# A change to a kernel

A Trainium2 kernel in Tile for eight cores. Each change is traced through the code before it is run; then its result is given, and at the end why.

## The inputs

From the reference program:

~~~python
D_MODEL = 1024
BATCH = 1
SEQ = 1024
DEPTH = 1
N_META = 16
GRID_W = 64
M_HEADS = 4
M_DV = 256
M_DK = 128
M_INNER = M_HEADS * M_DV
M_CONV = 3
M_CHUNK = 64
NA_HEADS = 8
NA_DH = 64
NA_INNER = NA_HEADS * NA_DH
NA_WIN_H_MAX = 8
NA_WIN_W = 16
NA_SEG_W = NA_WIN_W
NA_REGION_W = 2 * NA_WIN_W
N_BRANCH = 2
D_FF = 4 * D_MODEL
EPS = 1e-6
NEG_LOG_GATE = -1e9
OFF_MX = 0
OFF_MO = OFF_MX + M_INNER
OFF_MG = OFF_MO + M_INNER
OFF_Q = OFF_MG + 4 * M_HEADS
OFF_K = OFF_Q + NA_INNER
OFF_V = OFF_K + NA_INNER
OFF_G = OFF_V + NA_INNER
D_IN_PROJ = OFF_G + N_BRANCH * D_MODEL
kernel_name = "hybrid_mlstm_natten_block"
_first_inputs = setup_float32
_narrow_inputs = setup_float32
~~~

The reference program's inputs, by name, type and shape, before any split over the cores:

~~~text
x: bfloat16 [1, 1024, 1024]
meta_tokens: bfloat16 [16, 1024]
norm1_g: bfloat16 [1024]
w_in: bfloat16 [1024, 5648]
mlstm_conv_w: bfloat16 [3, 1, 1024]
mlstm_conv_b: bfloat16 [1024]
mlstm_wq: bfloat16 [4, 256, 128]
mlstm_wk: bfloat16 [4, 256, 128]
mlstm_gate_b: bfloat16 [4, 4]
mlstm_norm_g: bfloat16 [4, 256]
mlstm_skip: bfloat16 [1024]
na_q_norm_g: bfloat16 [64]
na_k_norm_g: bfloat16 [64]
na_rpb: bfloat16 [8, 15, 31]
na_meta_bias: bfloat16 [8, 16]
w_branch_a: bfloat16 [1024, 1024]
w_branch_b: bfloat16 [512, 1024]
w_out: bfloat16 [1024, 1024]
norm2_g: bfloat16 [1024]
w_ff1: bfloat16 [1024, 4096]
w_ff2: bfloat16 [4096, 1024]
~~~

## The kernel

This version passes the check below. Parts that the changes do not touch are left out, as marked.

~~~python
import numpy as np
import ml_dtypes
import concourse.bass as bass
import concourse.tile as tile
from concourse import mybir
from contextlib import ExitStack
BF = mybir.dt.bfloat16
F32 = mybir.dt.float32
ACT = mybir.ActivationFunctionType
ALU = mybir.AluOpType
AX = mybir.AxisListType
NEG = -1.0e30
RG = [list(range(8))]
# ... lines 14 to 45 left out
C_ID, C_TF, C_TB, C_CM, C_FL, C_MP, C_END = 0, 128, 256, 384, 448, 450, 452
def kernel(tc: tile.TileContext, ins: dict, outs: list) -> None:
# ... lines 48 to 50 left out
    jj = pid % 2
# ... lines 52 to 58 left out
    with ExitStack() as es:
        P0 = es.enter_context(tc.sbuf_pool(name="P", bufs=1))
        WP = es.enter_context(tc.sbuf_pool(name="WP", bufs=11))
# ... lines 62 to 64 left out
        ps2 = es.enter_context(tc.psum_pool(name="ps2", bufs=1))
        P = fe.enter_context(tc.sbuf_pool(name="PF", bufs=1))
        T1 = fe.enter_context(tc.sbuf_pool(name="T1", bufs=1))
        T2 = fe.enter_context(tc.sbuf_pool(name="T2", bufs=2))
        def bank(dt=F32):
            return ps1.tile([128, 2048 // (4 if dt == F32 else 2)], dt, name="bk", tag="bk")
        def gbank():
            return psg.tile([128, 512], F32, name="gk", tag="gk")
# ... lines 73 to 78 left out
        identB = cb[:, 0:128]
        revB = cb[:, 128:256]
        big = lambda shape: WP.tile(list(shape), BF, name="wbig", tag="wbig")
# ... lines 82 to 101 left out
        mbB = P.tile([128, 16], BF, name="mbB")
# ... lines 103 to 106 left out
        w_xm, w_o = w_xo[:, 0], w_xo[:, 1]
        nc.sync.dma_start(out=w_xm, in_=w_in[:, :, bass.ds(hh * 256, 256)])
        nc.sync.dma_start(out=tz[:, :], in_=rpad[:])
        ct = P0.tile([128, C_END], F32, name="ct")
        nc.sync.dma_start(out=ct[:], in_=ctab[:, :])
        nc.sync.dma_start(out=w_o, in_=w_in[:, :, bass.ds(hh * 256 + OFF_O, 256)])
        wq = P.tile([128, 2, 128], BF, name="wq")
        wk = P.tile([128, 2, 128], BF, name="wk")
        nc.sync.dma_start(out=wq[:], in_=ins["mlstm_wq"].rearrange("h (c p) d -> p (h c) d", p=128))
        nc.sync.dma_start(out=wk[:], in_=ins["mlstm_wk"].rearrange("h (c p) d -> p (h c) d", p=128))
        B2 = P.tile([128, 14, 64], BF, name="B2")
# ... lines 118 to 133 left out
        onesF = P.tile([128, 128], F32, name="onesF")
# ... lines 135 to 138 left out
        wbv = ins["w_branch_b"].rearrange("(k p) n -> p k n", p=128)
        wov = ins["w_out"].rearrange("(k p) n -> p k n", p=128)
        w1v = ins["w_ff1"].rearrange("(k p) n -> p k n", p=128)
        w2v = ins["w_ff2"].rearrange("(k p) n -> p k n", p=128)
        def wload(pool, src, shape=(128, 8, 512), **kw):
            t = pool.tile(list(shape), BF, **(kw or dict(name="wbig", tag="wbig")))
            nc.sync.dma_start(out=t[:], in_=src)
            return t
        xTt = [big((128, 4, 1024)) for _ in range(2)]
        xTk = lambda k, sl: xTt[k // 4][:, k % 4, sl]
        wg = [wload(WP, w_in[:, :, OFF_G + i * 512:OFF_G + (i + 1) * 512]) for i in range(4)]
        wa = [wload(WP, wav[:, :, i * 512:(i + 1) * 512]) for i in range(2)]
        identF = ct[:, C_ID:C_ID + 128]
# ... lines 152 to 156 left out
        def rsqrt_act(dst, src, scale, bias, pp=128):
# ... lines 158 to 196 left out
        kT = P.tile([64, 1040], BF, name="kT")
        vna = P.tile([128, 8, 64], BF, name="vna")
        vmx = P.tile([16, 64], BF, name="vmx")
        vhalf = P.tile([80, 4, 64], BF, name="vhalf")
        G = P.tile([128, 9, 4], F32, name="G")
# ... lines 202 to 204 left out
        LF = P.tile([128, 64], F32, name="LF")
        LI = P.tile([128, 64], F32, name="LI")
        LP = P.tile([128, 64], F32, name="LP")
# ... lines 208 to 210 left out
        def post_a(pq, nt, pp, ep, nm):
            sq = T2.tile([128, 2, 128], F32, name="sqq")
# ... lines 213 to 223 left out
        def post_b(pq, nt, pp, sv, nm):
            qk = P.tile([128, nt, 128], BF, name=f"qk{nm}", tag="qk" if nt == 1 else f"qk{nm % 2}")
            nc.vector.tensor_tensor(out=qk[0:pp, 0:nt, :].rearrange("p t (g d) -> p t g d", d=64),
                                    in0=pq[0:pp, 0:nt, 0:128].rearrange("p t (g d) -> p t g d", d=64),
                                    in1=sv.rearrange("p (t g) -> p t g", g=2).unsqueeze(3).to_broadcast([pp, nt, 2, 64]), op=ALU.mult)
            return qk
        pqs = {}
        def tm_mm(u):
            pq = gbank()
            pq3 = pq[:, 0:392].rearrange("p (t n) -> p t n", t=2)
            for t in range(2):
                o0 = (2 * u + t) * 128
# ... lines 236 to 247 left out
        def tm_b(u):
            pqs[u] = post_b(pqs[u], 2, 128, svs[u], u)
        def tm_tr(u):
            qk = pqs[u]
            ptk = bank(BF)
            for t in range(2):
                nc.tensor.transpose(ptk[0:64, t * 128:(t + 1) * 128], qk[:, t, 0:64], identB)
                nc.tensor.transpose(ptk[0:64, 256 + t * 128:256 + (t + 1) * 128], qk[:, t, 64:128], identB)
            nc.scalar.activation(qT[:, u * 256:(u + 1) * 256].rearrange("p (b c) -> p b c", c=64)[:, :, ::-1],
                                 ptk[0:64, 0:256].rearrange("p (b c) -> p b c", c=64), ACT.Copy, scale=gqs[:])
            nc.vector.tensor_scalar(kT[:, 16 + u * 256:16 + (u + 1) * 256], ptk[0:64, 256:512], V(21, 64), None, op0=ALU.mult)
# ... lines 259 to 265 left out
        nc.vector.tensor_copy(w_tm[:, :, 192:196], w16[:].rearrange("p k (g h) -> p k g h", h=4)[:, :, :, bass.ds(hh, 1)].rearrange("p k g h -> p k (g h)"))
        tm_mm(0)
        tm_a(0)
        j1 = T2.tile([128, 1024], BF, name="sqa", tag="cva")
# ... lines 270 to 276 left out
        tm_b(0)
# ... lines 278 to 280 left out
        tm_b(1)
        nc.vector.tensor_scalar(xsm[:], xsm[:], rss[:], None, op0=ALU.mult)
        ptv = bank(BF)
        nc.tensor.transpose(ptv[:, 0:22], vrow[:], identB[0:22, 0:22])
        vf = P0.tile([128, 22], F32, name="vf")
        nc.vector.tensor_copy(vf[:], ptv[:, 0:22])
        V = lambda c, p=128: vf[0:p, c:c + 1]
        gqs = P.tile([64, 1], F32, name="gqs")
        nc.vector.tensor_scalar(gqs[:], V(20, 64), 0.125, None, op0=ALU.mult)
        tm_tr(0)
        x_sq(4)
        x_sq(5)
        pts = bank(BF)
        for k in range(8):
            nc.tensor.transpose(pts[:, k * 18:(k + 1) * 18], xsm[:, k * 128:(k + 1) * 128], identB[0:18, 0:18])
        nc.vector.tensor_tensor(out=xsT[:], in0=pts[:, 0:144].rearrange("p (k t) -> p k t", t=18),
# ... lines 297 to 302 stand in the diff
        dgw = P.tile([128, 6, 128], BF, name="dgw")
        for w in range(6):
            nc.vector.tensor_scalar(dgw[:, w, :], identB, V(8 + w), None, op0=ALU.mult)
        tm_mm(3)
        tm_a(2)
        rso = P.tile([128, 4], F32, name="rso")
        nc.vector.tensor_copy(rso[:], rsx[:, bass.ds(jj * 4, 4)])
        rsD = T1.tile([128, 4, 128], F32, name="rsD", tag="cvt")
        nc.vector.tensor_tensor(out=rsD[:], in0=identF.unsqueeze(1).to_broadcast([128, 4, 128]), in1=rso[:].unsqueeze(2).to_broadcast([128, 4, 128]), op=ALU.mult)
        xms = P.tile([128, 2, 21], BF, name="xms")
        xmT = P.tile([128, 2, 514], BF, name="xmT")
        nc.gpsimd.memset(xms[:], 0.0)
        pqm = bank()
        pqm3 = pqm[:, 0:196].rearrange("p (t n) -> p t n", t=1)
        for k in range(8):
            nc.tensor.matmul(pqm[0:16, 0:196], lhsT=xsT[:, k, 0:16], rhs=w_tm[:, k, :], start=(k == 0), stop=(k == 7))
        pvm = bank()
        for k in range(8):
            nc.tensor.matmul(pvm[64:80, 0:64], lhsT=xsT[:, k, 0:16], rhs=w_tm[:, k, 128:192], start=(k == 0), stop=(k == 7))
        pms = bank()
        for c in range(2):
            for k in range(8):
                nc.tensor.matmul(pms[:, c * 18:(c + 1) * 18], lhsT=w_xm[:, k, c * 128:(c + 1) * 128], rhs=xsT[:, k, :], start=(k == 0), stop=(k == 7))
        tm_g(2)
        nc.vector.tensor_copy(G[0:16, 0, :], pqm[0:16, 192:196])
        tm_g(3)
        nc.vector.tensor_tensor(out=G[:], in0=G[:], in1=gbB[:].unsqueeze(1).to_broadcast([128, 9, 4]), op=ALU.add)
        gt = P.tile([128, 9, 2], F32, name="gt")
        gf = G[:].rearrange("p t (d g) -> p t d g", g=2)[:, :, :, 1]
        gi = G[:].rearrange("p t (d g) -> p t d g", g=2)[:, :, :, 0]
# ... lines 333 to 338 stand in the diff
        nc.vector.tensor_copy(xms[:, :, 1:19], pms[:, 0:36].rearrange("p (c t) -> p c t", c=2))
        nc.gpsimd.tensor_copy(xmT[:, :, 0:1], xms[:, :, bass.ds(jj * 2 + 16, 1)])
        nc.gpsimd.tensor_copy(xmT[:, :, 513:514], xms[:, :, bass.ds(jj * 2 + 18, 1)])
        nc.vector.tensor_copy(vhalf[64:80, :, :], pvm[64:80, 0:64].unsqueeze(1).to_broadcast([16, 4, 64]))
        prs = ps2.tile([128, 1024], F32, name="pS", tag="pS")[:, 0:512]
        nc.tensor.matmul(prs, lhsT=onesF[:], rhs=rsD[:].rearrange("p a b -> p (a b)"), start=True, stop=True)
        rsB = P.tile([128, 512], F32, name="rsB")
        nc.scalar.activation(rsB[:], prs, ACT.Copy)
        xq = P0.tile([128, 8, 128], BF, name="xq")
        xqr = P.tile([128, 128], F32, name="xqr")
# ... lines 349 to 366 stand in the diff
        ms_ctx.enter_context(tc.manual_schedule(engines={mybir.EngineType.PE, mybir.EngineType.Activation, mybir.EngineType.DVE}))
        gT = P0.tile([128, 16, 128], BF, name="gT")
        ob = P0.tile([128, 8, 64], BF, name="ob")
        nst = {}
        def na1(u):
            r = 2 * u
            r0 = min(max(r - 4, 0), 8)
            nk = 576 if r in (4, 6, 8, 10) else 512
            n = nk + 16
            pS = ps2.tile([128, 1024], F32, name="pS", tag="pS")
            ql = qT[:, u * 128:(u + 1) * 128]
            nc.tensor.matmul(pS[:, 0:512], lhsT=ql, rhs=kT[:, 16 + r0 * 64:16 + r0 * 64 + 512], start=True, stop=True)
            if nk == 576:
                nc.tensor.matmul(pS[:, 512:576], lhsT=ql, rhs=kT[:, 16 + r0 * 64 + 512:16 + r0 * 64 + 576], start=True, stop=True)
            nc.tensor.matmul(pS[:, nk:n], lhsT=ql, rhs=kT[:, 0:16], start=True, stop=True)
            nst[u] = (pS, r0, nk, n)
        def na1b(u):
            r = 2 * u
            pS, r0, nk, n = nst[u]
            sc = T2.tile([128, 592], F32, name="sc")
            mx = T2.tile([128, 1], F32, name="mx")
# ... lines 388 to 399 stand in the diff
            m = n - 512
# ... lines 401 to 407 stand in the diff
            po = bank()
            for b in range(4):
                nc.tensor.matmul(po[:, 0:64], lhsT=pTs[:, b * 128:(b + 1) * 128], rhs=vna[:, r0 // 2 + b, :], start=(b == 0), stop=False)
            vl = vhalf[0:m, u - 2, :] if nk == 576 else vmx[:]
# ... lines 412 to 458 stand in the diff
            nc.vector.tensor_tensor(out=t[:], in0=pmt[:], in1=rsB[:], op=ALU.mult)
            nc.scalar.activation(oT[:, c, :], t[:], ACT.Tanh, scale=0.5)
        xo = P.tile([128, 2, 512], BF, name="xo")
        xmm = P.tile([128, 2, 16], BF, name="xmm")
        def conv_mm(src, c, n):
            pc = bank()
            for w in range(3):
                nc.tensor.matmul(pc[:, 0:n], lhsT=dgw[:, 2 * w + c, :], rhs=src[:, c, w:w + n], start=(w == 0), stop=(w == 2))
            a1 = T2.tile([128, 512], F32, name="cva", tag="cva")
            nc.vector.tensor_scalar(a1[:, 0:n], pc[:, 0:n], V(14 + c), None, op0=ALU.add)
            th = T1.tile([128, 512], F32, name="cvt", tag="cvt")
            nc.scalar.activation(th[:, 0:n], a1[:, 0:n], ACT.Tanh, scale=0.5)
# ... lines 471 to 513 stand in the diff
        nc.vector.tensor_copy(bnd[:, 2:3], carB[:, bass.ds(jj * 31 + 5, 1)])
        gsel = P.tile([128, 6], F32, name="gsel")
        nc.vector.tensor_scalar(gsel[:, 0:4], ac[:, bass.ds(jj * 36 + 1, 4)], bnd[:, 2:3], None, op0=ALU.subtract)
# ... lines 517 to 619 stand in the diff
            return psS
        def s_w(i, psS):
            for d in range(2):
                lo, hi = (i * 128, 512) if d == 0 else (0, (i + 1) * 128)
                t = Et[d][:, i, lo:hi]
                nc.vector.tensor_tensor(out=t, in0=psS[:, lo:hi], in1=t, op=ALU.mult)
        hT = P.tile([128, 2, 512], BF, name="hT")
        mst = {}
        def m1(tb):
            tsl = slice(tb * 128, (tb + 1) * 128)
            pns = []
            for d in range(2):
                pn = gbank()
                srcs = range(0, tb + 1) if d == 0 else range(tb, 4)
                for i in srcs:
                    nc.tensor.matmul(pn[:, 0:257], lhsT=Et[d][:, i, tsl], rhs=vv[:, i, :], start=(i == srcs[0]), stop=False)
                nc.tensor.matmul(pn[:, 0:257], lhsT=qw[d][:, tsl], rhs=CC[d][:], start=False, stop=True)
                pns.append(pn)
            mst[tb] = pns
        def m1b(tb):
            pns = mst[tb]
            h = T2.tile([128, 256], F32, name="hcur")
            dn = T2.tile([128, 2], F32, name="dn")
            for d in range(2):
                nc.scalar.activation(dn[:, d:d + 1], pns[d][:, 256:257], ACT.Abs)
# ... lines 645 to 654 stand in the diff
            nc.gpsimd.tensor_scalar(hss[:], hss[:], 1.0 / 256, 1e-6, op0=ALU.mult, op1=ALU.add)
            powm(hss[:], 1)
            mst[tb] = (h, hss)
        def m2b(tb):
            h, hss = mst[tb]
            hn = T2.tile([128, 256], BF, name="hn")
            nc.vector.tensor_scalar(hn[:], h[:], hss[:], None, op0=ALU.mult)
            mst[tb] = hn
        def m3(tb):
            hn = mst[tb]
            pth = bank(BF)
# ... lines 666 to 755 stand in the diff
        W2 = es.enter_context(tc.sbuf_pool(name="W2", bufs=1, reuse_waits="tile"))
        x_own = W2.tile([128, 1024], BF, name="x_own")
        nc.scalar.dma_start(out=x_own[:], in_=x[bass.ds(pid * 128, 128), :])
        w1 += [wload(WP, w1v[:, :, i * 512:(i + 1) * 512]) for i in range(2, 6)]
        w1 += [wload(W2, w1v[:, :, i * 512:(i + 1) * 512], name=f"w1_{i}") for i in range(6, 8)]
        ya = W2.tile([128, 4, 256], BF, name="ya")
        nc.vector.tensor_copy(ya[:], rA[:].rearrange("p (h j) f -> p h j f", j=2)[:, :, bass.ds(jd, 1), :].rearrange("p h j f -> p h (j f)"))
        mixT = W2.tile([128, 8, 128], BF, name="mixT")
        ta_ = []
        for i in range(2):
            paa = bank()
# ... lines 767 to 770 left out
            nc.vector.scalar_tensor_tensor(out=t[:], in0=gT[:, i * 4:4 + i * 4, :].rearrange("p n t -> p (n t)"), scalar=1.0, in1=paa[:], op0=ALU.add, op1=ALU.mult)
            ta_.append(t)
        pyb = bank()
        for k in range(4):
            nc.tensor.matmul(pyb[:, k * 128:(k + 1) * 128], lhsT=rB[:, 2 * k:2 * k + 2, :].rearrange("p a b -> p (a b)"), rhs=revB, start=True, stop=True)
        ybT = W2.tile([128, 4, 128], BF, name="ybT")
        nc.vector.tensor_copy(ybT[:].rearrange("p a b -> p (a b)"), pyb[:])
        for i in range(2):
            pbb = bank()
            for n in range(4):
                for k in range(4):
                    nc.tensor.matmul(pbb[:, n * 128:(n + 1) * 128], lhsT=wb[:, k, i * 512 + n * 128:i * 512 + (n + 1) * 128], rhs=ybT[:, k, :], start=(k == 0), stop=(k == 3))
            tb_ = T3.tile([128, 512], F32, name="tmpb")
            nc.vector.scalar_tensor_tensor(out=tb_[:], in0=gT[:, 8 + i * 4:12 + i * 4, :].rearrange("p n t -> p (n t)"), scalar=1.0, in1=pbb[:], op0=ALU.add, op1=ALU.mult)
            nc.vector.tensor_tensor(out=mixT[:, i * 4:(i + 1) * 4, :].rearrange("p n t -> p (n t)"), in0=ta_[i][:], in1=tb_[:], op=ALU.add)
        w2 = {}
        w2s = lambda q, s: w2v[:, s * 16:(s + 1) * 16, q * 256:(q + 1) * 256]
        for i, (q, s) in enumerate([(q, s) for q in range(4) for s in range(2)]):
            if i < 5:
                w2[q, s] = wload(W2, w2s(q, s), (128, 16, 256), name=f"w2_{i}")
# ... lines 791 to 797 left out
        for i in range(2):
            sl = slice(i * 512, (i + 1) * 512)
# ... lines 800 to 823 left out
        of = W2.tile([128, 4, 256], BF, name="of")
        with tc.collective(replica_groups=RG, shared_outs=rO, sems=4) as cc:
            incs = []
            for q in range(4):
# ... lines 828 to 831 left out
                inc = cc.remote_dma_broadcast_einops(rO[q], of[:, q, :], remote_sem=cc.sems[q], repeat="R p f -> S p R f")
                cc.wait_inc(cc.sems[q], inc, acquire=[rO[q]])
        for q in range(4):
            nc.scalar.dma_start(out=out[:, q * 256:(q + 1) * 256].rearrange("(r p) f -> p r f", p=128), in_=rO[q])
~~~

## The check

Each version is built for the chip and then run in the instruction-level simulator with its race detector on. The run must end, and the outputs must be finite and agree with the reference within bounds. A version can fail by a data race, a semaphore race, a deadlock, NaN or inf, wrong values, a read of memory that it has not written, or a refusal by the build. The simulator fills memory that was never written with NaN and refuses most reads of bytes that still belong to an earlier tile. Tile gives a tile its slot at its first write; tiles of one tag take their slots in the order in which the code first writes them, while other ready work may be reordered; a deadlock over slots is found when the kernel is built.

## Change 1, to the kernel above

~~~diff
--- before.py
+++ after.py
@@ -297,6 +297,16 @@
                                 in1=g1[:].unsqueeze(2).to_broadcast([128, 8, 18]), op=ALU.mult)
         x_sq(6)
         x_sq(7)
+        cm = ct[:, C_CM:C_CM + 64]
+        BT = {}
+        def bt_make(r, s0, nr):
+            t = P.tile([128, nr * 64 + 16], BF, name=f"bt{r}")
+            nc.gpsimd.tensor_tensor(out=t[:, 0:nr * 64].rearrange("p (a b) -> p a b", b=64), in0=B2[:, s0 - 2:s0 - 2 + nr, :],
+                                    in1=cm.unsqueeze(1).to_broadcast([128, nr, 64]), op=ALU.add)
+            nc.gpsimd.tensor_copy(t[:, nr * 64:], mbB[:])
+            BT[r] = t
+        bt_make(0, 8, 8)
+        bt_make(2, 6, 8)
         x_stats(1)
         tm_mm(2)
         tm_tr(1)
@@ -333,6 +343,12 @@
         nc.scalar.activation(gt[:], gf, ACT.Abs)
         nc.scalar.activation(gt[:], gt[:], ACT.Exp, scale=-1.0)
         nc.scalar.activation(gt[:], gt[:], ACT.Ln, bias=1.0)
+        bt_make(4, 4, 9)
+        nc.gpsimd.memset(BT[4][0:64, 512:576], NEG)
+        nc.gpsimd.memset(BT[4][64:128, 0:64], NEG)
+        for r in (6, 8, 10):
+            BT[r] = BT[4]
+        bt_make(12, 4, 8)
         tm_a(3)
         svm = post_a(pqm3, 1, 16, None, "m")
         tm_b(2)
@@ -349,18 +365,7 @@
         nc.gpsimd.tensor_copy(xqr[:], rsB[:].rearrange("p (a b) -> p a b", b=128)[:, bass.ds(pid % 4, 1), :].rearrange("p a b -> p (a b)"))
         for e in range(2):
             nc.gpsimd.tensor_tensor(out=xq[:, 4 * e:4 * e + 4, :], in0=xTt[e][:, :, bass.ds(pid * 128, 128)], in1=xqr[:].unsqueeze(1).to_broadcast([128, 4, 128]), op=ALU.mult)
-        cm = ct[:, C_CM:C_CM + 64]
-        BT = {}
-        for r, s0, nr in ((0, 8, 8), (2, 6, 8), (4, 4, 9), (12, 4, 8), (14, 2, 8)):
-            t = P.tile([128, nr * 64 + 16], BF, name=f"bt{r}")
-            nc.gpsimd.tensor_tensor(out=t[:, 0:nr * 64].rearrange("p (a b) -> p a b", b=64), in0=B2[:, s0 - 2:s0 - 2 + nr, :],
-                                    in1=cm.unsqueeze(1).to_broadcast([128, nr, 64]), op=ALU.add)
-            nc.gpsimd.tensor_copy(t[:, nr * 64:], mbB[:])
-            BT[r] = t
-        nc.gpsimd.memset(BT[4][0:64, 512:576], NEG)
-        nc.gpsimd.memset(BT[4][64:128, 0:64], NEG)
-        for r in (6, 8, 10):
-            BT[r] = BT[4]
+        bt_make(14, 2, 8)
         for n in range(4):
             nc.gpsimd.tensor_copy(vhalf[0:64, n, :], vna[0:64, 4 + n, :])
         ms_ctx.close()
@@ -388,12 +393,11 @@
             nc.vector.tensor_tensor_reduce(out=sc[:, 0:n], in0=pS[:, 0:n], in1=BT[r][:], scale=1.0, scalar=-3.0e38, op0=ALU.add, op1=ALU.max, accum_out=mx[:])
             nc.vector.tensor_scalar(mx[:], mx[:], -1.0, None, op0=ALU.mult)
             pr = T2.tile([128, 592], BF, name="pr")
-            rs = T2.tile([128, 1], F32, name="rs")
+            rs = P.tile([128, 1], F32, name=f"rs{u}")
             nc.scalar.activation(pr[:, 0:n], sc[:, 0:n], ACT.Exp, bias=mx[:], accum_out=rs[:])
             nst[u] = (pr, rs, r0, nk, n)
         def na2(u):
             pr, rs, r0, nk, n = nst[u]
-            nc.vector.reciprocal(rs[:], rs[:])
             pT = bank(BF)
             for b in range(4):
                 nc.tensor.transpose(pT[:, b * 128:(b + 1) * 128], pr[:, b * 128:(b + 1) * 128], identB)
@@ -401,7 +405,8 @@
             nc.tensor.transpose(pT[0:m, 512:640], pr[:, 512:n], identB)
             pTs = T2.tile([128, 640], BF, name="pTs")
             nc.vector.tensor_copy(pTs[:, 0:512], pT[:, 0:512])
-            nc.scalar.activation(pTs[0:m, 512:640], pT[0:m, 512:640], ACT.Copy)
+            nc.vector.tensor_copy(pTs[0:m, 512:640], pT[0:m, 512:640])
+            nc.vector.reciprocal(rs[:], rs[:])
             nst[u] = (pTs, rs, r0, nk, m)
         def na3(u):
             pTs, rs, r0, nk, m = nst[u]
@@ -412,47 +417,15 @@
             nc.tensor.matmul(po[:, 0:64], lhsT=pTs[0:m, 512:640], rhs=vl, start=False, stop=True)
             nc.scalar.activation(ob[:, u, :], po[:, 0:64], ACT.Copy, scale=rs[:])
         def gates(i):
-            pg = ps2.tile([128, 1024], F32, name="pS", tag="pS") if i < 4 else bank()
+            pg = bank()
             for n in range(2):
                 nn = 2 * i + n
                 for k in range(8):
                     nc.tensor.matmul(pg[:, n * 128:(n + 1) * 128], lhsT=wg[nn // 4][:, k, (nn % 4) * 128:(nn % 4 + 1) * 128], rhs=xq[:, k, :], start=(k == 0), stop=(k == 7))
             nc.scalar.activation(gT[:, 2 * i:2 * i + 2, :], pg[:, 0:256].rearrange("p (n t) -> p n t", n=2), ACT.Tanh, scale=0.5)
-        def xm_mm(c):
-            pmt = bank()
-            for k in range(8):
-                nc.tensor.matmul(pmt[:], lhsT=w_xm[:, k, c * 128:(c + 1) * 128], rhs=xTk(k, bass.ds(jj * 512, 512)), start=(k == 0), stop=(k == 7))
-            return pmt
-        pm0 = xm_mm(0)
-        nc.vector.tensor_copy(LI[:].rearrange("p (d t) -> p t d", d=2)[:, 1:9, :], gi[:, 1:9, :])
-        nc.vector.tensor_tensor(out=LI[:, 0:1], in0=gi[:, 0:1, 0], in1=ct[:, C_MP:C_MP + 1], op=ALU.add)
-        nc.vector.scalar_tensor_tensor(out=LF[:].rearrange("p (d t) -> p t d", d=2)[:, 1:9, :], in0=gf[:, 1:9, :], scalar=0.0, in1=gt[:, 1:9, :], op0=ALU.min, op1=ALU.subtract)
-        nc.vector.scalar_tensor_tensor(out=LF[0:16, 0:1], in0=gf[0:16, 0:1, 0], scalar=0.0, in1=gt[0:16, 0:1, 0], op0=ALU.min, op1=ALU.subtract)
-        cs = P.tile([128, 64], F32, name="cs")
-        nc.vector.tensor_tensor_scan(out=LP[:, 1:10], data0=LF[:, 0:9], data1=LF[:, 0:9], initial=0.0, op0=ALU.add, op1=ALU.bypass)
-        nc.vector.tensor_tensor_scan(out=cs[:, 0:9], data0=LF[:, 32:41], data1=LF[:, 32:41], initial=0.0, op0=ALU.add, op1=ALU.bypass)
-        nc.vector.tensor_scalar(LP[:, 32:41], cs[:, 0:9], cs[:, 8:9], -1.0, op0=ALU.subtract, op1=ALU.mult)
-        tm_tr(2)
-        pb = gbank()
-        for d, tri in ((0, C_TF), (1, C_TB)):
-            nc.tensor.matmul(pb[:, d * 32:(d + 1) * 32], lhsT=ct[:, tri:tri + 128], rhs=LF[:, d * 32:(d + 1) * 32], start=True, stop=False)
-            nc.tensor.matmul(pb[:, d * 32:(d + 1) * 32], lhsT=onesF[:], rhs=LP[:, d * 32:(d + 1) * 32], start=False, stop=True)
-        nc.vector.tensor_tensor(out=xmT[:, 0, 1:513], in0=pm0[:], in1=rsB[:], op=ALU.mult)
-        pm1 = xm_mm(1)
-        ac = P.tile([128, 64], F32, name="ac")
-        nc.vector.tensor_tensor(out=ac[:], in0=LI[:], in1=pb[:, 0:64], op=ALU.subtract)
-        bc = P.tile([128, 64], F32, name="bc")
-        nc.scalar.activation(bc[:], pb[:, 0:64], ACT.Copy)
-        tm_b(3)
-        qkm = post_b(pqm3, 1, 16, svm, "m")
-        nc.vector.tensor_copy(vmx[:], pqm[0:16, 128:192])
-        gates(0)
-        nc.vector.tensor_tensor(out=xmT[:, 1, 1:513], in0=pm1[:], in1=rsB[:], op=ALU.mult)
-        def o_mm(c):
-            pmt = bank()
-            for k in range(8):
-                nc.tensor.matmul(pmt[:], lhsT=w_o[:, k, c * 128:(c + 1) * 128], rhs=xTk(k, bass.ds(jj * 512, 512)), start=(k == 0), stop=(k == 7))
-            return pmt
+        def mm8(pmt, w, c, k0, k1):
+            for k in range(k0, k1):
+                nc.tensor.matmul(pmt[:], lhsT=w[:, k, c * 128:(c + 1) * 128], rhs=xTk(k, bass.ds(jj * 512, 512)), start=(k == 0), stop=(k == 7))
         oT = P.tile([128, 2, 512], BF, name="oT")
         def o_post(c, pmt):
             t = T2.tile([128, 512], F32, name="cva", tag="cva")
@@ -471,43 +444,67 @@
             return a1, th
         def conv_fin(dst, c, n, at):
             nc.vector.scalar_tensor_tensor(out=dst[:, c, 0:n], in0=at[1][:, 0:n], scalar=1.0, in1=at[0][:, 0:n], op0=ALU.add, op1=ALU.mult)
+        oh = P.tile([64, 8], F32, name="oh")
+        for d in range(2):
+            nc.gpsimd.tensor_copy(oh[:, d * 4:d * 4 + 4], identF[0:64, bass.ds(jj * 4 + (1 + 32 * d), 4)])
+        flg = P.tile([128, 2], F32, name="flg")
+        nc.gpsimd.tensor_copy(flg[:, 0:1], ct[:, bass.ds(jj + C_FL, 1)])
+        nc.gpsimd.tensor_copy(flg[:, 1:2], ct[:, bass.ds((1 - jj) + C_FL, 1)])
+        vv = P.tile([128, 5, 257], BF, name="vv")
+        nc.gpsimd.memset(vv[:, :, 256:257], 1.0)
+        pm0 = bank()
+        mm8(pm0, w_xm, 0, 0, 8)
+        nc.vector.tensor_copy(LI[:].rearrange("p (d t) -> p t d", d=2)[:, 1:9, :], gi[:, 1:9, :])
+        nc.vector.tensor_tensor(out=LI[:, 0:1], in0=gi[:, 0:1, 0], in1=ct[:, C_MP:C_MP + 1], op=ALU.add)
+        nc.vector.scalar_tensor_tensor(out=LF[:].rearrange("p (d t) -> p t d", d=2)[:, 1:9, :], in0=gf[:, 1:9, :], scalar=0.0, in1=gt[:, 1:9, :], op0=ALU.min, op1=ALU.subtract)
+        nc.vector.scalar_tensor_tensor(out=LF[0:16, 0:1], in0=gf[0:16, 0:1, 0], scalar=0.0, in1=gt[0:16, 0:1, 0], op0=ALU.min, op1=ALU.subtract)
+        cs = P.tile([128, 64], F32, name="cs")
+        nc.vector.tensor_tensor_scan(out=LP[:, 1:10], data0=LF[:, 0:9], data1=LF[:, 0:9], initial=0.0, op0=ALU.add, op1=ALU.bypass)
+        nc.vector.tensor_tensor_scan(out=cs[:, 0:9], data0=LF[:, 32:41], data1=LF[:, 32:41], initial=0.0, op0=ALU.add, op1=ALU.bypass)
+        nc.vector.tensor_scalar(LP[:, 32:41], cs[:, 0:9], cs[:, 8:9], -1.0, op0=ALU.subtract, op1=ALU.mult)
+        po0 = bank()
+        mm8(po0, w_o, 0, 0, 5)
+        pb = gbank()
+        for d, tri in ((0, C_TF), (1, C_TB)):
+            nc.tensor.matmul(pb[:, d * 32:(d + 1) * 32], lhsT=ct[:, tri:tri + 128], rhs=LF[:, d * 32:(d + 1) * 32], start=True, stop=False)
+            nc.tensor.matmul(pb[:, d * 32:(d + 1) * 32], lhsT=onesF[:], rhs=LP[:, d * 32:(d + 1) * 32], start=False, stop=True)
+        nc.vector.tensor_tensor(out=xmT[:, 0, 1:513], in0=pm0[:], in1=rsB[:], op=ALU.mult)
+        ac = P.tile([128, 64], F32, name="ac")
+        nc.vector.tensor_tensor(out=ac[:], in0=LI[:], in1=pb[:, 0:64], op=ALU.subtract)
+        bc = P.tile([128, 64], F32, name="bc")
+        nc.scalar.activation(bc[:], pb[:, 0:64], ACT.Copy)
+        mm8(po0, w_o, 0, 5, 8)
+        ao = P.tile([128, 8], F32, name="ao")
+        for d in range(2):
+            nc.gpsimd.tensor_copy(ao[:, d * 4:d * 4 + 4], ac[:, bass.ds(jj * 4 + (1 + 32 * d), 4)])
         par = gbank()
         nc.tensor.transpose(par[0:64, 0:128], ac[:], identF)
         aR = P.tile([64, 128], F32, name="aR")
         nc.vector.tensor_copy(aR[:], par[0:64, 0:128])
         cmx = P.tile([64, 1], F32, name="cmx")
         nc.vector.tensor_reduce(out=cmx[:], in_=aR[:], axis=AX.X, op=ALU.max)
-        tm_tr(3)
-        ptk = bank(BF)
-        nc.tensor.transpose(ptk[0:64, 0:16], qkm[0:16, 0, 64:128], identB[0:16, 0:16])
-        nc.vector.tensor_scalar(kT[:, 0:16], ptk[0:64, 0:16], V(21, 64), None, op0=ALU.mult)
+        pm1 = bank()
+        mm8(pm1, w_xm, 1, 0, 2)
         pcm = gbank()
         nc.tensor.transpose(pcm[0:1, 0:64], cmx[:], identF[0:64, 0:64])
-        at = conv_mm(xmT, 0, 512)
-        Al = P.tile([64, 128], F32, name="Al")
-        nc.vector.tensor_tensor_scan(out=Al[0:32, :], data0=aR[0:32, :], data1=aR[0:32, :], initial=NEG, op0=ALU.max, op1=ALU.max)
-        nc.vector.tensor_tensor_scan(out=Al[32:64, ::-1], data0=aR[32:64, ::-1], data1=aR[32:64, ::-1], initial=NEG, op0=ALU.max, op1=ALU.max)
         cmr = P.tile([1, 64], F32, name="cmr")
         nc.vector.tensor_copy(cmr[:], pcm[0:1, 0:64])
         nc.vector.tensor_tensor_scan(out=car[:, 1:9], data0=cmr[:, 0:8], data1=cmr[:, 0:8], initial=0.0, op0=ALU.max, op1=ALU.max)
         nc.vector.tensor_tensor_scan(out=car[:, 32:40][:, ::-1], data0=cmr[:, 33:41][:, ::-1], data1=cmr[:, 33:41][:, ::-1], initial=0.0, op0=ALU.max, op1=ALU.max)
-        conv_fin(xo, 0, 512, at)
-        gates(1)
-        at = conv_mm(xmT, 1, 512)
+        tm_tr(2)
+        mm8(pm1, w_xm, 1, 2, 4)
         pcc = gbank()
         nc.tensor.transpose(pcc[0:64, 0:1], car[:], identF[0:1, 0:1])
         nc.tensor.matmul(pcc[:, 64:128], lhsT=onesF[0:1, :], rhs=car[:], start=True, stop=True)
+        Al = P.tile([64, 128], F32, name="Al")
+        nc.vector.tensor_tensor_scan(out=Al[0:32, :], data0=aR[0:32, :], data1=aR[0:32, :], initial=NEG, op0=ALU.max, op1=ALU.max)
+        nc.vector.tensor_tensor_scan(out=Al[32:64, ::-1], data0=aR[32:64, ::-1], data1=aR[32:64, ::-1], initial=NEG, op0=ALU.max, op1=ALU.max)
         carB = P.tile([128, 64], F32, name="carB")
         A = P.tile([64, 128], F32, name="A")
         carc = P.tile([64, 1], F32, name="carc")
         nc.vector.tensor_copy(carc[:], pcc[0:64, 0:1])
         nc.vector.tensor_scalar(A[:], Al[:], carc[:], None, op0=ALU.max)
         nc.vector.tensor_copy(carB[:], pcc[:, 64:128])
-        conv_fin(xo, 1, 512, at)
-        gates(2)
-        flg = P.tile([128, 2], F32, name="flg")
-        nc.gpsimd.tensor_copy(flg[:, 0:1], ct[:, bass.ds(jj + C_FL, 1)])
-        nc.gpsimd.tensor_copy(flg[:, 1:2], ct[:, bass.ds((1 - jj) + C_FL, 1)])
         bnd = P.tile([128, 4], F32, name="bnd")
         nc.gpsimd.tensor_copy(bnd[:, 0:1], carB[:, bass.ds(jj * 4 + 1, 1)])
         nc.gpsimd.tensor_copy(bnd[:, 1:2], carB[:, bass.ds(jj * 4 + 36, 1)])
@@ -517,103 +514,52 @@
         nc.vector.tensor_scalar(gsel[:, 4:5], ac[:, 0:1], bnd[:, 2:3], 0.0, op0=ALU.subtract, op1=ALU.min)
         nc.vector.tensor_scalar(gsel[:, 5:6], ac[:, 0:1], bnd[:, 0:1], 0.0, op0=ALU.subtract, op1=ALU.min)
         nc.scalar.activation(gsel[:], gsel[:], ACT.Exp)
-        at = [conv_mm(xms, c, 16) for c in range(1)]
-        conv_fin(xmm, 0, 16, at[0])
-        at = conv_mm(xms, 1, 16)
-        conv_fin(xmm, 1, 16, at)
+        nc.vector.tensor_tensor(out=gsel[:, 4:5], in0=gsel[:, 4:5], in1=flg[:, 1:2], op=ALU.mult)
+        mm8(pm1, w_xm, 1, 4, 8)
         pac = gbank()
         nc.tensor.transpose(pac[:, 0:64], A[:], identF[0:64, 0:64])
-        nc.vector.tensor_tensor(out=gsel[:, 4:5], in0=gsel[:, 4:5], in1=flg[:, 1:2], op=ALU.mult)
-        vv = P.tile([128, 5, 257], BF, name="vv")
-        nc.gpsimd.memset(vv[:, :, 256:257], 1.0)
-        for i in range(2):
-            pv = bank(BF)
-            for e in range(2):
-                for c in range(2):
-                    o0 = 1 + (2 * i + e) * 128
-                    nc.tensor.transpose(pv[:, e * 256 + c * 128:e * 256 + (c + 1) * 128], xmT[:, c, o0:o0 + 128], identB)
-            nc.scalar.activation(vv[:, 2 * i:2 * i + 2, 0:256], pv[:, 0:512].rearrange("p (e f) -> p e f", e=2), ACT.Copy)
-        pv = bank(BF)
-        for c in range(2):
-            nc.tensor.transpose(pv[0:16, c * 128:(c + 1) * 128], xms[:, c, 1:17], identB)
-        nc.scalar.activation(vv[0:16, 4, 0:256], pv[0:16, 0:256], ACT.Copy)
-        pko = bank()
-        for i in range(4):
-            for c in range(2):
-                nc.tensor.matmul(pko[:, i * 128:(i + 1) * 128], lhsT=xo[:, c, i * 128:(i + 1) * 128], rhs=wk[:, c, :], start=(c == 0), stop=(c == 1))
-        kw = P.tile([128, 6, 128], BF, name="kw")
-        for i in range(4):
-            nc.vector.tensor_scalar(kw[:, i, :], pko[:, i * 128:(i + 1) * 128], gsel[:, i:i + 1], 0.5, op0=ALU.mult, op1=ALU.mult)
-        pkm = bank()
-        for c in range(2):
-            nc.tensor.matmul(pkm[0:16, 0:128], lhsT=xmm[:, c, :], rhs=wk[:, c, :], start=(c == 0), stop=(c == 1))
-        for e in range(2):
-            nc.vector.tensor_scalar(kw[0:16, 4 + e, :], pkm[0:16, 0:128], gsel[0:16, 4 + e:5 + e], 0.5, op0=ALU.mult, op1=ALU.mult)
-        po0 = o_mm(0)
-        pC = bank()
-        for i in range(4):
-            nc.tensor.matmul(pC[:, 0:257], lhsT=kw[:, i, :], rhs=vv[:, i, :], start=(i == 0), stop=False)
-        nc.tensor.matmul(pC[:, 0:257], lhsT=kw[0:16, 4, :], rhs=vv[0:16, 4, :], start=False, stop=True)
-        Cs = P0.tile([128, 257], BF, name="Cs")
-        nc.scalar.activation(Cs[:], pC[:, 0:257], ACT.Copy)
-        rC = P0.tile([128, 8, 257], BF, name="rC")
-        with tc.collective(replica_groups=RG, shared_outs=[rC[:]], sems=1) as cc:
-            (sc_,) = cc.sems
-            ic = cc.remote_dma_broadcast_einops(rC[:], Cs[:], remote_sem=sc_, repeat="R p f -> S p R f")
-            cc.wait_inc(sc_, ic, acquire=[rC[:]])
-        pCm = bank()
-        nc.tensor.matmul(pCm[:, 0:257], lhsT=kw[0:16, 5, :], rhs=vv[0:16, 4, :], start=True, stop=True)
         em_all = P.tile([128, 64], F32, name="em_all")
         nc.vector.tensor_tensor(out=em_all[:], in0=pac[:, 0:64], in1=bc[:], op=ALU.add)
         em = P.tile([128, 8], F32, name="em")
-        ao = P.tile([128, 8], F32, name="ao")
-        oh = P.tile([64, 8], F32, name="oh")
         for d in range(2):
             nc.gpsimd.tensor_copy(em[:, d * 4:d * 4 + 4], em_all[:, bass.ds(jj * 4 + (1 + 32 * d), 4)])
-            nc.gpsimd.tensor_copy(ao[:, d * 4:d * 4 + 4], ac[:, bass.ds(jj * 4 + (1 + 32 * d), 4)])
-            nc.gpsimd.tensor_copy(oh[:, d * 4:d * 4 + 4], identF[0:64, bass.ds(jj * 4 + (1 + 32 * d), 4)])
-        ABt = P.tile([128, 2, 512], F32, name="ABt")
-        QS = 0.5 * (128 ** -0.5)
-        pqq = bank()
-        for c in range(2):
-            nc.tensor.matmul(pqq[:], lhsT=wq[:, c, :], rhs=xo[:, c, :], start=(c == 0), stop=(c == 1))
-        pkk = bank()
-        for c in range(2):
-            nc.tensor.matmul(pkk[:], lhsT=wk[:, c, :], rhs=xo[:, c, :], start=(c == 0), stop=(c == 1))
+        nc.vector.tensor_tensor(out=xmT[:, 1, 1:513], in0=pm1[:], in1=rsB[:], op=ALU.mult)
+        tm_b(3)
+        qkm = post_b(pqm3, 1, 16, svm, "m")
+        nc.vector.tensor_copy(vmx[:], pqm[0:16, 128:192])
+        at0 = conv_mm(xmT, 0, 512)
+        conv_fin(xo, 0, 512, at0)
+        pAs = []
         for d in range(2):
             pA = gbank()
             for i in range(4):
                 nc.tensor.matmul(pA[:, i * 128:(i + 1) * 128], lhsT=oh[:, d * 4 + i:d * 4 + i + 1].to_broadcast([64, 128]), rhs=A[:], start=True, stop=True)
-            nc.vector.tensor_copy(ABt[:, d, :], pA[:])
-        o_post(0, po0)
-        po1 = o_mm(1)
-        o_post(1, po1)
-        nc.scalar.activation(em[:], em[:], ACT.Exp, scale=-1.0)
-        Cm = P.tile([128, 257], F32, name="Cm")
-        nc.vector.tensor_scalar(Cm[:], pCm[:, 0:257], flg[:, 1:2], None, op0=ALU.mult)
-        qt = P.tile([128, 512], BF, name="qt")
-        nc.scalar.activation(qt[:], pqq[:], ACT.Copy, scale=QS)
-        kt = P.tile([128, 512], BF, name="kt")
-        nc.scalar.activation(kt[:], pkk[:], ACT.Copy, scale=0.5)
+            pAs.append(pA)
+        at1 = conv_mm(xmT, 1, 512)
+        conv_fin(xo, 1, 512, at1)
+        tm_tr(3)
+        ptk = bank(BF)
+        nc.tensor.transpose(ptk[0:64, 0:16], qkm[0:16, 0, 64:128], identB[0:16, 0:16])
+        nc.vector.tensor_scalar(kT[:, 0:16], ptk[0:64, 0:16], V(21, 64), None, op0=ALU.mult)
         Et = [P.tile([128, 4, 512], BF, name=f"E{d}") for d in range(2)]
         def e_make(i):
             for d in range(2):
                 lo, hi = (i * 128, 512) if d == 0 else (0, (i + 1) * 128)
                 t = Et[d][:, i, :]
-                nc.scalar.activation(t[:, lo:hi], ABt[:, d, lo:hi], ACT.Exp, scale=-1.0, bias=ao[:, d * 4 + i:d * 4 + i + 1])
+                nc.scalar.activation(t[:, lo:hi], pAs[d][:, lo:hi], ACT.Exp, scale=-1.0, bias=ao[:, d * 4 + i:d * 4 + i + 1])
                 dg = t[:, i * 128:(i + 1) * 128]
                 sg = 1 if d == 0 else -1
                 nc.gpsimd.affine_select(out=dg, in_=dg, pattern=[[sg, 128]], compare_op=ALU.is_ge, fill=0.0, base=0, channel_multiplier=-sg)
-        qw = []
+        qw, wts = [], []
+        def wt_make(d):
+            wt = P.tile([128, 512], BF, name=f"wt{d}")
+            nc.scalar.activation(wt[:], pAs[d][:], ACT.Exp, scale=-1.0, bias=bnd[:, d:d + 1])
+            wts.append(wt)
         def qw_make(d):
-            wt = P.tile([128, 512], BF, name=f"wt{d}")
-            nc.scalar.activation(wt[:], ABt[:, d, :], ACT.Exp, scale=-1.0, bias=bnd[:, d:d + 1])
             t = P.tile([128, 512], BF, name=f"qw{d}")
-            nc.vector.tensor_tensor(out=t[:], in0=qt[:], in1=wt[:], op=ALU.mult)
+            nc.vector.tensor_tensor(out=t[:], in0=qt[:], in1=wts[d][:], op=ALU.mult)
             qw.append(t)
-        wb = wload(WP, wbv[:, :, :], (128, 4, 1024))
-        wo = [wload(WP, wov[:, :, i * 512:(i + 1) * 512]) for i in range(2)]
-        w1 = [wload(WP, w1v[:, :, i * 512:(i + 1) * 512]) for i in range(2)]
+        o_post(0, po0)
         def s_mm(i):
             psS = bank()
             nc.tensor.matmul(psS[:], lhsT=kt[:, i * 128:(i + 1) * 128], rhs=qt[:], start=True, stop=True)
@@ -645,10 +591,10 @@
             nc.vector.tensor_tensor(out=dn[:], in0=dn[:], in1=em[:].rearrange("p (d t) -> p d t", d=2)[:, :, tb], op=ALU.max)
             nc.vector.reciprocal(dn[:], dn[:])
             nc.scalar.activation(h[:], pns[0][:, 0:256], ACT.Copy, scale=dn[:, 0:1])
+            mst[tb] = (pns, h, dn)
+        def m1c(tb):
+            pns, h, dn = mst[tb]
             nc.vector.scalar_tensor_tensor(out=h[:], in0=pns[1][:, 0:256], scalar=dn[:, 1:2], in1=h[:], op0=ALU.mult, op1=ALU.add)
-            mst[tb] = h
-        def m2(tb):
-            h = mst[tb]
             hs = T1.tile([128, 256], F32, name="hs")
             hss = T2.tile([128, 1], F32, name="hss")
             nc.scalar.activation(hs[:], h[:], ACT.Square, accum_out=hss[:])
@@ -666,90 +612,177 @@
             for c in range(2):
                 nc.tensor.transpose(pth[:, c * 128:(c + 1) * 128], hn[:, c * 128:(c + 1) * 128], identB)
             nc.scalar.activation(hT[:, :, tb * 128:(tb + 1) * 128], pth[:, 0:256].rearrange("p (c t) -> p c t", c=2), ACT.Copy)
+        ysend = P0.tile([128, 8, 256], BF, name="ysend")
+        ys = ysend[:].rearrange("p (a b) (c t) -> p a b c t", a=2, c=2)
+        gh = P.tile([128, 4], F32, name="gh")
+        zz = [P.tile([128, 512], BF, name=f"z{c}") for c in range(2)]
+        def z_skip():
+            nc.vector.tensor_scalar(gh[:, 0:2], vf[:, 18:20], 0.5, None, op0=ALU.mult)
+            nc.vector.tensor_scalar(gh[:, 2:4], vf[:, 16:18], 0.25, None, op0=ALU.mult)
+            for c in range(2):
+                nc.vector.tensor_scalar(zz[c][:], xo[:, c, :], gh[:, 2 + c:3 + c], None, op0=ALU.mult)
+        def y_out(e):
+            sl = slice(e * 256, (e + 1) * 256)
+            for c in range(2):
+                z = zz[c]
+                nc.vector.scalar_tensor_tensor(out=z[:, sl], in0=hT[:, c, sl], scalar=gh[:, c:c + 1], in1=z[:, sl], op0=ALU.mult, op1=ALU.add)
+                nc.vector.scalar_tensor_tensor(out=ys[:, 0, 2 * e:2 * e + 2, c, :], in0=oT[:, c, sl].rearrange("p (b t) -> p b t", b=2), scalar=1.0,
+                                               in1=z[:, sl].rearrange("p (b t) -> p b t", b=2), op0=ALU.add, op1=ALU.mult)
+                nc.gpsimd.tensor_copy(ys[:, 1, 2 * e:2 * e + 2, c, :], ys[:, 0, 2 * e:2 * e + 2, c, :])
+        wb = wload(WP, wbv[:, :, :], (128, 4, 1024))
+        wo = [wload(WP, wov[:, :, i * 512:(i + 1) * 512]) for i in range(2)]
+        w1 = [wload(WP, w1v[:, :, i * 512:(i + 1) * 512]) for i in range(2)]
+        na1(0)
+        po1 = bank()
+        mm8(po1, w_o, 1, 0, 4)
         e_make(0)
-        gates(3)
-        na1(0)
+        at = conv_mm(xms, 0, 16)
+        conv_fin(xmm, 0, 16, at)
+        at = conv_mm(xms, 1, 16)
+        conv_fin(xmm, 1, 16, at)
+        na1b(0)
+        for i in range(2):
+            pv = bank(BF)
+            for e in range(2):
+                for c in range(2):
+                    o0 = 1 + (2 * i + e) * 128
+                    nc.tensor.transpose(pv[:, e * 256 + c * 128:e * 256 + (c + 1) * 128], xmT[:, c, o0:o0 + 128], identB)
+            nc.scalar.activation(vv[:, 2 * i:2 * i + 2, 0:256], pv[:, 0:512].rearrange("p (e f) -> p e f", e=2), ACT.Copy)
+        pko = bank()
+        for i in range(4):
+            for c in range(2):
+                nc.tensor.matmul(pko[:, i * 128:(i + 1) * 128], lhsT=xo[:, c, i * 128:(i + 1) * 128], rhs=wk[:, c, :], start=(c == 0), stop=(c == 1))
+        kw = P.tile([128, 6, 128], BF, name="kw")
+        for i in range(4):
+            nc.vector.tensor_scalar(kw[:, i, :], pko[:, i * 128:(i + 1) * 128], gsel[:, i:i + 1], 0.5, op0=ALU.mult, op1=ALU.mult)
+        mm8(po1, w_o, 1, 4, 8)
+        o_post(1, po1)
+        na1(1)
+        pv = bank(BF)
+        for c in range(2):
+            nc.tensor.transpose(pv[0:16, c * 128:(c + 1) * 128], xms[:, c, 1:17], identB)
+        nc.scalar.activation(vv[0:16, 4, 0:256], pv[0:16, 0:256], ACT.Copy)
+        pkm = bank()
+        for c in range(2):
+            nc.tensor.matmul(pkm[0:16, 0:128], lhsT=xmm[:, c, :], rhs=wk[:, c, :], start=(c == 0), stop=(c == 1))
+        for e in range(2):
+            nc.vector.tensor_scalar(kw[0:16, 4 + e, :], pkm[0:16, 0:128], gsel[0:16, 4 + e:5 + e], 0.5, op0=ALU.mult, op1=ALU.mult)
+        pC = bank()
+        for i in range(4):
+            nc.tensor.matmul(pC[:, 0:257], lhsT=kw[:, i, :], rhs=vv[:, i, :], start=(i == 0), stop=False)
+        nc.tensor.matmul(pC[:, 0:257], lhsT=kw[0:16, 4, :], rhs=vv[0:16, 4, :], start=False, stop=True)
+        Cs = P0.tile([128, 257], BF, name="Cs")
+        nc.scalar.activation(Cs[:], pC[:, 0:257], ACT.Copy)
+        rC = P0.tile([128, 8, 257], BF, name="rC")
+        with tc.collective(replica_groups=RG, shared_outs=[rC[:]], sems=1) as cc:
+            (sc_,) = cc.sems
+            ic = cc.remote_dma_broadcast_einops(rC[:], Cs[:], remote_sem=sc_, repeat="R p f -> S p R f")
+            cc.wait_inc(sc_, ic, acquire=[rC[:]])
+        na1b(1)
+        na2(0)
+        QS = 0.5 * (128 ** -0.5)
+        pCm = bank()
+        nc.tensor.matmul(pCm[:, 0:257], lhsT=kw[0:16, 5, :], rhs=vv[0:16, 4, :], start=True, stop=True)
+        Cm = P.tile([128, 257], F32, name="Cm")
+        nc.vector.tensor_scalar(Cm[:], pCm[:, 0:257], flg[:, 1:2], None, op0=ALU.mult)
+        pqq = bank()
+        for c in range(2):
+            nc.tensor.matmul(pqq[:], lhsT=wq[:, c, :], rhs=xo[:, c, :], start=(c == 0), stop=(c == 1))
+        qt = P.tile([128, 512], BF, name="qt")
+        nc.scalar.activation(qt[:], pqq[:], ACT.Copy, scale=QS)
+        na1(2)
+        pkk = bank()
+        for c in range(2):
+            nc.tensor.matmul(pkk[:], lhsT=wk[:, c, :], rhs=xo[:, c, :], start=(c == 0), stop=(c == 1))
+        kt = P.tile([128, 512], BF, name="kt")
+        nc.scalar.activation(kt[:], pkk[:], ACT.Copy, scale=0.5)
+        e_make(1)
+        gates(0)
+        na1b(2)
+        na2(1)
+        na3(0)
         b0 = s_mm(0)
-        e_make(1)
-        qw_make(0)
-        na1b(0)
-        b1 = s_mm(1)
-        gates(4)
+        na1(3)
         s_w(0, b0)
         e_make(2)
-        na1(1)
+        gates(1)
+        b1 = s_mm(1)
         s_w(1, b1)
+        na1b(3)
+        na2(2)
+        na3(1)
+        e_make(3)
+        wt_make(0)
+        wt_make(1)
+        na1(4)
         b0 = s_mm(2)
-        e_make(3)
+        gates(2)
+        s_w(2, b0)
+        nc.scalar.activation(em[:], em[:], ACT.Exp, scale=-1.0)
+        b1 = s_mm(3)
+        qw_make(0)
+        na1b(4)
+        na2(3)
+        na3(2)
+        na1(5)
+        gates(3)
+        s_w(3, b1)
         qw_make(1)
-        na2(0)
-        na1b(1)
-        b1 = s_mm(3)
-        gates(5)
-        s_w(2, b0)
-        na1(2)
-        s_w(3, b1)
         Cf = P.tile([128, 257], BF, name="Cf")
         Cb = P.tile([128, 257], BF, name="Cb")
         cin = rC[:, bass.ds(hh * 2 + (1 - jj), 1), :].rearrange("p o f -> p (o f)")
         nc.vector.scalar_tensor_tensor(out=Cf[:], in0=cin, scalar=flg[:, 0:1], in1=Cm[:], op0=ALU.mult, op1=ALU.add)
         nc.vector.tensor_scalar(Cb[:], cin, flg[:, 1:2], None, op0=ALU.mult)
         CC = [Cf, Cb]
-        def period(u, mm=(), fin=(), sq=None, nrm=None, tr=None, g=None):
-            na2(u - 1)
-            na3(u - 2)
-            na1b(u)
-            if u < 7:
-                na1(u + 1)
-            if tr is not None:
-                m3(tr)
-            for tb in fin:
-                m1b(tb)
-            for tb in mm:
-                m1(tb)
-            if sq is not None:
-                m2(sq)
-            if nrm is not None:
-                m2b(nrm)
-            if g is not None:
-                gates(g)
-        period(2, mm=(0,), g=6)
-        period(3, fin=(0,), mm=(1,), sq=0)
-        period(4, fin=(1,), mm=(2,), sq=1, nrm=0)
-        period(5, fin=(2,), mm=(3,), sq=2, nrm=1, tr=0)
-        period(6, fin=(3,), sq=3, nrm=2, tr=1)
+        m1(0)
+        m1b(0)
+        na1b(5)
+        na2(4)
+        m1c(0)
+        na3(3)
+        na1(6)
+        gates(4)
+        m1(1)
+        z_skip()
+        m1b(1)
+        na1b(6)
+        na2(5)
+        m2b(0)
+        m1c(1)
+        na3(4)
+        na1(7)
+        gates(5)
+        m3(0)
+        m1(2)
+        m1b(2)
+        na1b(7)
+        na2(6)
+        m2b(1)
+        m1c(2)
+        na3(5)
+        gates(6)
+        m3(1)
+        m1(3)
+        m1b(3)
+        na2(7)
+        m2b(2)
+        m1c(3)
+        na3(6)
+        y_out(0)
         m3(2)
-        m2b(3)
-        ysend = P0.tile([128, 8, 256], BF, name="ysend")
-        ys = ysend[:].rearrange("p (a b) (c t) -> p a b c t", a=2, c=2)
-        gh = P.tile([128, 4], F32, name="gh")
-        nc.vector.tensor_scalar(gh[:, 0:2], vf[:, 18:20], 0.5, None, op0=ALU.mult)
-        nc.vector.tensor_scalar(gh[:, 2:4], vf[:, 16:18], 0.25, None, op0=ALU.mult)
-        zz = []
-        for c in range(2):
-            z = T2.tile([128, 512], BF, name="z")
-            nc.vector.tensor_scalar(z[:], xo[:, c, :], gh[:, 2 + c:3 + c], None, op0=ALU.mult)
-            zz.append(z)
-        period(7)
-        m3(3)
-        for c in range(2):
-            z = zz[c]
-            nc.vector.scalar_tensor_tensor(out=z[:], in0=hT[:, c, :], scalar=gh[:, c:c + 1], in1=z[:], op0=ALU.mult, op1=ALU.add)
-            nc.vector.scalar_tensor_tensor(out=ys[:, 0, :, c, :], in0=oT[:, c, :].rearrange("p (b t) -> p b t", b=4), scalar=1.0,
-                                           in1=z[:].rearrange("p (b t) -> p b t", b=4), op0=ALU.add, op1=ALU.mult)
-            nc.gpsimd.tensor_copy(ys[:, 1, :, c, :], ys[:, 0, :, c, :])
+        na3(7)
         rA = P0.tile([128, 8, 256], BF, name="rA")
         rB = P0.tile([128, 8, 64], BF, name="rB")
         with tc.collective(replica_groups=RG, shared_outs=[rA[:], rB[:]], sems=2) as cc:
             sa, sb = cc.sems
+            ib = cc.remote_dma_broadcast_einops(rB[:], ob[:], remote_sem=sb, rearrange="R p S t -> S p R t")
+            cc.wait_inc(sb, ib, acquire=[rB[:]])
+            gates(7)
+            m2b(3)
+            m3(3)
+            y_out(1)
             ia = cc.remote_dma_broadcast_einops(rA[:], ysend[:], remote_sem=sa, rearrange="R p S t -> S p R t")
             cc.wait_inc(sa, ia, acquire=[rA[:]])
-            na2(7)
-            na3(6)
-            na3(7)
-            ib = cc.remote_dma_broadcast_einops(rB[:], ob[:], remote_sem=sb, rearrange="R p S t -> S p R t")
-            cc.wait_inc(sb, ib, acquire=[rB[:]])
-        gates(7)
         ms_ctx.close()
         fe.close()
         T3 = es.enter_context(tc.sbuf_pool(name="T3", bufs=2, reuse_waits="tile"))
~~~

### Trace

1. The diff, hunk by hunk.
 - Front: `bt_make(r, s0, nr)` replaces the BT loop. Tables 0 and 2 come before `x_stats(1)`, tables 4 and 12 after `gt`, and 14 stays late. All are GpSimd in SBUF.
 - `na1b`/`na2`: `rs` becomes eight P tiles, the reciprocal moves, and the copy of `pTs[0:m, 512:640]` goes from ACT to DVE.
 - `gates` always takes `bank()`; `mm8` splits the k loop.
 - `oh`, `flg`, `vv`'s memset and `ao` move up. `ABt` goes, and ACT reads PSUM `pAs` directly.
 - `m1b` splits into `m1b`/`m1c`; `m2` merges into `m1c`; `z` becomes the P tiles `z0`, `z1`; `y_out(e)` works in halves.
 - The schedule is rewritten by hand; `ib` is sent before `ia`.

2. Slot counts. The `bufs` of `ps1` and `psg` are left out. `ps2` holds one [128,1024] F32 tile, two banks of eight. In the old code `po0`, `pCm`, `pqq` and `pkk` were all written in PE order before `o_post(0, po0)`, so `ps1` has at least 4. `m1` holds two `gbank` tiles, so `psg` has at least 2. That adds to eight: `ps1` = 4, `psg` = 2.

3. Do the BT tables read unwritten bytes? `bt_make(0, 8, 8)` reads `B2[:, 6:14]`, the end of 14; `bt_make(4, 4, 9)` reads 2:11 and gives 592 columns, equal to n for r = 4 to 10; r = 14 reads 0:8. `ct` is loaded near the top. The lines that fill `B2` and `mbB` are left out but stand before `bt_make`. The two NEG memsets follow table 4 on the same tile, so Tile orders them. Every r has an entry before `na1b`.

4. Can `bank` run out where `pm0`, `po0` and `pm1` are open? `pqm` lives until `vmx`, now after `xmT[:, 1]`. Live at `mm8(po0, w_o, 0, 0, 5)`: `pqm`, `pm0`, `po0`. DVE then reads `pm0` into `xmT[:, 0]`, which needs only `rsB`. Live at `mm8(pm1, ..., 0, 2)`: `pqm`, `po0`, `pm1`. `tm_tr(2)` takes the fourth, freed by the qT activation and the kT copy, neither of which needs a later PE write. Four of four; slots come from a free pool, so the long-lived `pqm` does not block a turn. `pm1` is then read, `pqm` freed by `qkm` and `vmx`, and `conv_mm` has room.

5. Are split accumulation groups harmed? `po0` runs k 0..4, then the `pb` matmuls, then 5..7; `pm1` is cut at 2 and 4, `po1` at 4. The Trainium skill's PSUM page says a starting matmul clears the written bits of its own 2 KiB bank in the quadrants it writes. The intruders are in other tiles, each a whole bank, so no partial sum is overwritten. Start stays at k = 0 only.

6. `gbank` order with two slots. `pqs[3]` holds one until `tm_b(3)`. The other passes `pb` (read by `ac`, `bc`), `par` (`aR`), `pcm` (`cmr`), `pcc` (`carc`, `carB`), `pac` (`em_all`). Each reader stands before the next first write, and none waits on a later PE instruction. `tm_b(3)` then comes before the two `pA` tiles. These stay until `e_make(3)` and `wt_make(1)`, which precede `m1(0)`; nothing takes a `gbank` between them.

7. `m1` with two slots: m1(0), m1b(0), m1c(0), then m1(1). `m1c(0)` reads `pns[1]` on DVE behind `na1b(5)` and `na2(4)`, whose PE parts (`na1(5)`, the transposes) are issued before `m1(1)`. The later trips have the same order: m1c(1) before m1(2), m1c(2) before m1(3).

8. `pS` has one slot. `na1b(u)` always precedes `na1(u+1)`: 0 then 1, 4 then 5, 6 then 7. `prs` is read into `rsB` before `na1(0)`. No cycle.

9. T2 pairs. `pr`: na1b(2) follows na2(0); na1b(5) follows na2(3); na1b(7) follows na2(5). `pTs`: na2(2) follows na3(0); na2(7) follows na3(5). `hcur`: m1b(2) follows m2b(0), and m1b(3) follows m2b(1). `hss`: m1c(2) follows m2b(1). `hn`: m3(0) follows m2b(0), and m3(1) comes before m2b(2). `cva` and `cvt` are used up by each `conv_fin` or `o_post` before the next pair. All two-slot turns close.

10. Do the dictionary states match? `m1b` unpacks the `m1` list and stores `(pns, h, dn)`; `m1c` unpacks that and stores `(h, hss)` after `powm`; `m2b` stores `hn`; `m3` reads it. For tb = 3 the order is m1, m1b, m1c, m2b inside the collective, m3. `na2` and `na3` follow their predecessors for every u, ending with na3(7).

11. Values. `e_make` and `wt_make` read `pAs` instead of its F32 copy: the same numbers; the PSUM page allows ScalarE to read PSUM. `s_w(i)` follows `e_make(i)` each time; `qw_make` follows `wt_make` and `qt`; `em` gets its Exp before `m1b(0)`. `Cm` has `flg`, copied earlier. `rs{u}` is written by `accum_out`, inverted in `na2`, and scales in `na3`. The DVE copy has m = 16 or 80 partitions, bf16 PSUM to SBUF, a legal read; its neighbouring copy is on the same engine.

12. `y_out(0)` reads `hT` columns 0:256, written by m3(0) and m3(1), and `z_skip` has filled `zz` and `gh` before it. `y_out(1)` reads 256:512 after m3(2) and m3(3). The block index `2*e:2*e+2` with t = 128 covers all four blocks, both copies of `a`, so `ysend` is complete before `ia`.

13. Weights: `wb`, `wo`, `w1` are written through SP before `po1` reads `w_o`. Could SP hold a slot that PE needs? The loads wait for the last readers of `wbig` tiles; those PE matmuls wait on no later SP load. With the 11 slots not fully listed, no printed line makes a cycle.

14. Collectives: `ob` is finished by `na3(7)` before `ib`. `sb` and `sa` each carry one send and one wait. If GpSimd waits for `rB` ahead of `y_out(1)`'s copies, every core has already sent `ob`, so no circle arises between cores. `rC` is read by `Cf` after its acquire.

15. Space: `z` leaves T2 (2 × 1024 bytes) and enters P in the same amount; `ABt` gives back 4096 bytes; eight `rs` tiles are small. The total falls.

16. Weighing: the tightest new place is step 4, with `pqm`, `po0`, `pm1` and the transposes filling all four banks; the qT and kT reads of `tm_tr(2)` free the fourth. The `bufs` inferred in step 2 carry some doubt. No fault was met, so the forecast is a pass, with a slot deadlock as the remaining risk.

Verdict before the run: it passes the check (chance of passing: 80 in 100).

### Result

The version passed the check.

## Why change 1 passed

A near version deadlocked:

~~~text
concourse.bass_interp.DeadlockException: Deadlock detected!
Tile rs_915 (needed by I-916, InstActivation from kernel.py::397) is waiting for a slot of tag 'rs' (without tag= or offset=, a tile's tag is its name) of pool 'T2' (bufs=2); all of that tag's slots are held by rs_792, rs_858.
Tile wbig_1405 (needed by I-1406, InstDMACopy from kernel.py::145) is waiting for a slot of tag 'wbig' (without tag= or offset=, a tile's tag is its name) of pool 'WP' (bufs=11); all of that tag's slots are held by wbig_1403, wbig_185, wbig_187, wbig_189, wbig_191, wbig_193, wbig_747, wbig_749, wbig_751, wbig_753, wbig_755.
[cut]
~~~

From that version to this one:

~~~diff
--- before.py
+++ after.py
@@ -394,5 +394,5 @@
             nc.vector.tensor_scalar(mx[:], mx[:], -1.0, None, op0=ALU.mult)
             pr = T2.tile([128, 592], BF, name="pr")
-            rs = T2.tile([128, 1], F32, name="rs")
+            rs = P.tile([128, 1], F32, name=f"rs{u}")
             nc.scalar.activation(pr[:, 0:n], sc[:, 0:n], ACT.Exp, bias=mx[:], accum_out=rs[:])
             nst[u] = (pr, rs, r0, nk, n)
@@ -588,5 +588,6 @@
             dn = T2.tile([128, 2], F32, name="dn")
             for d in range(2):
-                nc.vector.tensor_tensor(out=dn[:, d:d + 1], in0=pns[d][:, 256:257], in1=em[:, d * 4 + tb:d * 4 + tb + 1], op=ALU.abs_max)
+                nc.scalar.activation(dn[:, d:d + 1], pns[d][:, 256:257], ACT.Abs)
+            nc.vector.tensor_tensor(out=dn[:], in0=dn[:], in1=em[:].rearrange("p (d t) -> p d t", d=2)[:, :, tb], op=ALU.max)
             nc.vector.reciprocal(dn[:], dn[:])
             nc.scalar.activation(h[:], pns[0][:, 0:256], ACT.Copy, scale=dn[:, 0:1])
~~~

The deciding place is the lifetime of `rs`. `na1b(u)` writes it through `accum_out=rs[:]`, and its last reader is the ACT copy in `na3(u)` with `scale=rs[:]`. The new order is `na1b(2)`, `na2(1)`, `na3(0)`, under a manual schedule that includes Activation. When the third Exp is issued, `na3(0)` and `na3(1)` are still to come, so three sums are live together. `rs = P.tile([128, 1], F32, name=f"rs{u}")` gives each u its own tag and slot, so no Exp waits for a later copy. The second hunk of that diff changes only how `dn` is computed; the printed message names no tile of it.

The near version kept `T2.tile(..., name="rs")` with two slots. Its message says that `rs_915`, needed by an InstActivation, waits while `rs_792` and `rs_858` hold both; since tiles of one tag are first written in code order, and `na1b(2)` is the first that finds no free slot, these are u = 2, 0 and 1. The slot of u = 0 is freed by an ACT copy that stands behind the waiting Exp on the same engine, so the order closes a cycle. The stalled `wbig_1405` is likely a consequence.

The kernel before the change also had two slots, but `period(u)` ran `na2(u - 1)`, `na3(u - 2)`, then `na1b(u)`, which freed the slot first. The rule, that a tile's slot is freed only after its last access (here a read, in `na3`), comes from the message and the code. The build stopped there, so that version was never simulated.

On a chip. No chip run of this version is shown, and a pass in the simulator leaves that open.

The trace in hindsight. The forecast was right. The deciding place was touched but not tested: step 1 notes that `rs` becomes eight P tiles and step 11 names its writer, inverter and reader, but step 9 counts `pr`, `pTs`, `hcur`, `hss` and `hn` and never asks why two `rs` slots would fail at `na1b(2)`. The pass settles the doubts of steps 2, 4 and 13 about slot deadlocks. Step 2 inferred the pool sizes, and step 13 rested on lines left out. Step 14's conditional Pool wait for `rB` does not arise, because `cc.wait_inc` by default executes nothing and holds no engine.

To carry over. When a hand-written schedule moves a producer ahead of the last reader of an older tile of the same tag, count the tiles of that tag live at that point on the engine that runs both, and compare with `bufs`.
